# A change to a kernel

A Trainium2 kernel in Tile. Each change is traced through the code before it is run; then its result is given, and at the end why.

## The inputs

From the reference program:

~~~python
D_MODEL = 1024
BATCH = 1
SEQ = 1024
DEPTH = 2
N_CONV_LAYERS = DEPTH // 2
N_ATTN_LAYERS = DEPTH - N_CONV_LAYERS
N_HEADS = 8
HEAD_DIM = D_MODEL // (2 * N_HEADS)
V_HEAD_DIM = 2 * HEAD_DIM
CONV_WIDTH = 31
FFN_CONV_WIDTH = 3
D_FF = ((8 * D_MODEL // 3 + 255) // 256) * 256
N_BUCKETS = 32
MAX_DISTANCE = 128
MAX_EXACT = N_BUCKETS // 2
Q_BLOCK = 128
EPS = 1e-6
kernel_name = "yoco_conformer_diffattn_hybrid"
_drawn_inputs = setup_inputs
def setup_inputs(seed: int = 0) -> dict:
    key = jax.random.key(seed)
    ks = jax.random.split(key, 25)
    f32 = jnp.float32
    def nrm(k, shape, s):
        return jax.random.normal(k, shape, f32) * s
    D, F, H, A, Bn = D_MODEL, D_FF, N_HEADS, N_CONV_LAYERS, N_ATTN_LAYERS
    return {
        "x": nrm(ks[0], (BATCH, SEQ, D), 1.0),
        "c": nrm(ks[1], (BATCH, D), 1.0),
        "mod_w": nrm(ks[2], (DEPTH, D, 6 * D), D ** -0.5),
        "mod_b": nrm(ks[3], (DEPTH, 6 * D), 0.02),
        "norm_g": 1.0 + nrm(ks[4], (DEPTH, 4, D), 0.05),
        "cm_w1": nrm(ks[5], (A, D, 2 * D), D ** -0.5),
        "cm_b1": nrm(ks[6], (A, 2 * D), 0.02),
        "cm_dw": nrm(ks[7], (A, CONV_WIDTH, D), CONV_WIDTH ** -0.5),
        "cm_dwb": nrm(ks[8], (A, D), 0.02),
        "cm_ln_g": 1.0 + nrm(ks[9], (A, D), 0.05),
        "cm_ln_b": nrm(ks[10], (A, D), 0.02),
        "cm_w2": nrm(ks[11], (A, D, D), D ** -0.5),
        "cm_b2": nrm(ks[12], (A, D), 0.02),
        "kv_norm_g": 1.0 + nrm(ks[13], (D,), 0.05),
        "w_k": nrm(ks[14], (D, H * 2 * HEAD_DIM), D ** -0.5),
        "w_v": nrm(ks[15], (D, H * V_HEAD_DIM), D ** -0.5),
        "w_q": nrm(ks[16], (Bn, D, H * 2 * HEAD_DIM), D ** -0.5),
        "lam": nrm(ks[17], (Bn, 4, HEAD_DIM), 0.1),
        "subln_g": 1.0 + nrm(ks[18], (Bn, V_HEAD_DIM), 0.05),
        "w_o": nrm(ks[19], (Bn, H * V_HEAD_DIM, D), (H * V_HEAD_DIM) ** -0.5),
        "rel_bias": nrm(ks[20], (N_BUCKETS, H), 0.5),
        "ffn_w_in": nrm(ks[21], (DEPTH, D, 2 * F), D ** -0.5),
        "ffn_dw": nrm(ks[22], (DEPTH, FFN_CONV_WIDTH, 2 * F), FFN_CONV_WIDTH ** -0.5),
        "ffn_dwb": nrm(ks[23], (DEPTH, 2 * F), 0.02),
        "ffn_w_out": nrm(ks[24], (DEPTH, F, D), F ** -0.5),
    }
def setup_inputs(seed=0):
    import zlib
    import numpy as np
    out = dict(_drawn_inputs(seed))
    spreads = {}
    factors = {'cm_b1': 4.677, 'cm_ln_b': 3.483, 'lam': 3.822, 'ffn_dwb': 3.51}
    for name, (base, spread) in spreads.items():
        noise = np.random.default_rng([zlib.crc32(name.encode()), seed]).standard_normal(out[name].shape)
        drawn = base * np.exp(spread * noise) if base else spread * noise
        out[name] = __import__('jax').numpy.asarray(drawn.astype(out[name].dtype))
    for name, factor in factors.items():
        out[name] = (out[name] * factor).astype(out[name].dtype)
    return out
~~~

## The kernel

This version passes the check below. Parts that the changes do not touch are left out, as marked.

~~~python
import itertools
import math
from contextlib import ExitStack
import numpy as np
import concourse.bass as bass
import concourse.tile as tile
from concourse import mybir
from concourse.masks import make_identity
from concourse._compat import with_exitstack
F32 = mybir.dt.float32
F32R = mybir.dt.float32r
I32 = mybir.dt.int32
AF = mybir.ActivationFunctionType
ALU = mybir.AluOpType
AX = mybir.AxisListType
P = 128
S = 1024
D = 1024
KC = D // P
NT = 4
HALF = 512
NH = 8
HD = 64
F = 2816
FC = F // P
CW = 31
HIST = CW - 1
EPS = 1e-6
LINIT = 0.8 - 0.6 * math.exp(-0.3)
NEG = -1e30
NRAW = 3
NW = 2
NS2 = 3
NHT = 8
NDG = 2
NXT = 2
NTAP = 3
NSG = 1
TA, TB = 7, 0
P1, P2, P3, P4 = 1, 1, 0.7, 1
BPOS = [6]
BMID = 4
GPOS = 2
XB = 0
SQA, SQB = 0, 8
NCB, CBE = 44, 60
MB = 10
AE, BE = 52, 52
FBN, WOP = 54, 6
ZB0 = 2
GW = 384
PARTS = [(0, 8), (8, 16), (16, 22)]
PARTS_LAST = [(0, 6), (6, 12), (12, 18), (18, 22)]
COLS = {}
NCOL0 = 2 * 6 * 8 + 2 * 4 * 8
_n = 0
for _name, _w in [("modb", 2 * 6 * 8), ("normg", 2 * 4 * 8), ("kvg", 8), ("b1", 16), ("dw", CW * 8),
                  ("dwb", 8), ("lng", 8), ("lnb", 8), ("fdw", 2 * 3 * 44), ("fdwb", 2 * 44), ("subg", 1)]:
# ... lines 59 to 65 stand in the diff
QS = 10
TOK = (1, 6, 2, 5, 3, 7, 4)
BANK = {1: 0, 2: 0, 6: 1, 5: 2, 3: 2, 7: 3, 4: 3}
OPEN = (1, 6, 5, 7)
BSRC = {1: (0, 0), 2: (0, 1), 3: (1, 1)}
TSRC = {5: (0, 0), 4: (0, 1), 7: (1, 0), 6: (1, 1)}
ASRC = {1: 0, 7: 1, 2: 2, 4: 3, 5: 4, 6: 5, 3: 6}
def interleave(main, *others):
    state = [[g, n, a, b, 0] for g, n, a, b in others]
    step = 0
    for _ in main:
        step += 1
        for st in state:
            g, n, a, b, done = st
            want = n if step >= b else int(n * max(0, step - a) / (b - a))
            while st[4] < want:
                if next(g, "end") == "end":
                    st[4] = 10 ** 9
                else:
                    st[4] += 1
    for st in state:
        for _ in st[0]:
            pass
def drain(g):
    for _ in g:
        pass
@with_exitstack
def trunk(ctx: ExitStack, tc: tile.TileContext, x, mw, cols, grow, w1, w2, wk, wv, wq, wo, win, wout, relb, onehot, lamr, out):
    nc = tc.nc
    V, A, G, T = nc.vector, nc.scalar, nc.gpsimd, nc.tensor
    dma = nc.sync.dma_start
    PSUM = bass.MemoryType.PSUM
    cst = ctx.enter_context(tc.tile_pool(name="cst", bufs=1))
    dr = ctx.enter_context(tc.tile_pool(name="dr", bufs=1, space=bass.MemoryType.DRAM))
    hT = ctx.enter_context(tc.tile_pool(name="hT", bufs=NHT))
    front = ExitStack()
    fc = front.enter_context(tc.tile_pool(name="fc", bufs=1))
    wp = front.enter_context(tc.tile_pool(name="wp", bufs=NW))
    big = front.enter_context(tc.tile_pool(name="big", bufs=1))
    pu = front.enter_context(tc.tile_pool(name="pu", bufs=2, space=PSUM))
    py = front.enter_context(tc.tile_pool(name="py", bufs=4, space=PSUM))
    pm = front.enter_context(tc.tile_pool(name="pm", bufs=2, space=PSUM))
    uid = [0]
    def nm(s):
        uid[0] += 1
        return f"{s}_{uid[0]}"
# ... lines 112 to 118 left out
        return pool.tile([P, 512], F32, tag=tag, name=nm(name or "P" + tag))
# ... lines 120 to 122 left out
    G.memset(ones, 1.0)
    crow = fc.tile([P, D], F32, name="crow")
    dma(out=crow, in_=grow[1].broadcast_to([P, D]))
    sv0 = cst.tile([P, NCOL0], F32, name="sv0")
    dma(out=sv0, in_=cols[:, 0:NCOL0])
# ... lines 128 to 149 left out
    def wsplit(src, mk=None):
        raw = wp.tile([P, 1024], F32, tag="raw", bufs=NRAW, name=nm("raw"))
        dma(out=raw, in_=src)
        plan["debt"] += plan["pool"]
        e = V
        if plan["debt"] >= 1.0:
            plan["debt"] -= 1.0
            e = G
        if mk is not None:
# ... lines 159 to 172 left out
    def hpair():
        return hT.tile([P, 512], F32R, tag="h", name=nm("hT")), hT.tile([P, 512], F32R, tag="l", name=nm("hT"))
# ... lines 175 to 185 left out
    def tokmm(act, wsrc, nh, evac, rows_in_turn=False, post=None):
# ... lines 187 to 196 left out
        if rows_in_turn:
            ws = [wsplit(wsrc(nh, pr)) for pr in range(n // 2)]
            for t in range(NT):
# ... lines 200 to 202 left out
                if post is not None:
# ... lines 204 to 206 left out
        for pr in range(n // 2):
            w = wsplit(wsrc(nh, pr))
            for f in (2 * pr, 2 * pr + 1):
# ... lines 210 to 214 left out
        if post is not None:
# ... lines 216 to 222 left out
    ALL = slice(0, D)
    def halfcols(nh):
        return slice(nh * 512, (nh + 1) * 512)
# ... lines 226 to 231 left out
    def transposing(xn, res, *outs, keep=None):
        for k in range(KC):
            ps = pbank(pm, "m")
            for t in range(NT):
                T.transpose(ps[:, t * P:(t + 1) * P], xn[t][:, k * P:(k + 1) * P], ident)
            for r, (mk, scale, shift) in zip(res, outs):
                hf = s2('hf')
                if shift is None:
                    A.activation(hf, ps, AF.Copy, scale=scale[:, k:k + 1])
                else:
                    A.activation(hf, ps, AF.Identity, bias=shift[:, k:k + 1], scale=scale[:, k:k + 1])
                if keep is not None:
                    dma(out=keep[k // 2][:, (k % 2) * 512:(k % 2 + 1) * 512], in_=hf)
                hi, lo = mk()
                V.tensor_copy(hi, hf)
                V.tensor_tensor(out=lo, in0=hf, in1=hi.bitcast(F32), op=ALU.subtract)
                r.append((hi, lo))
            yield
    def transposed(xn, mk, scale, shift):
        res = []
        drain(transposing(xn, [res], (mk, scale, shift)))
# ... lines 253 to 264 left out
    def load_late(y, src):
        xt = s4()
        G.tensor_copy(xt[0:1, 0:1], y[0:1, 0:1])
        dma(out=xt, in_=src)
# ... lines 269 to 288 left out
        dma(out=raw, in_=mw[l, v, k])
# ... lines 290 to 301 left out
    def mod_scale(l, v, g, r):
        yield from mod_col(l, v, r)
        mod_gain(l, g, r)
    def gate_row(l, v, g, r, gdr=None):
        m = sm(8)
        yield from mod_col(l, v, m)
        V.tensor_tensor(out=m, in0=m, in1=col("normg", (l * 4 + g) * 8, 8), op=ALU.mult)
        if gdr is None:
            gdr = dr.tile([1, D], F32, name=nm("gdr"))
        dma(out=gdr[0].rearrange("(k p) -> p k", p=P), in_=m)
        if r is not None:
# ... lines 313 to 317 left out
    def chain(*gs):
        for g in gs:
            yield from g
    xd = [[dr.tile([P, D], F32, name=f"xd{i}_{t}") for t in range(2 * NT)] for i in range(3)]
    def ffn(l, half, hT, y, gn, ss2, parts=PARTS, last=None):
        def wsrc(part):
            return lambda nh, pr: wout[l, nh, (part[0] // 2) + pr]
        for ip, part in enumerate(parts):
# ... lines 326 to 352 left out
            for nh in range(2):
                def evac(t, nh, ps):
                    sl = slice(nh * 512, (nh + 1) * 512)
# ... lines 356 to 359 left out
                def post(t, nh):
                    gated(y, t, nh, gn, ss2, G if last and nh == 1 else None)
# ... lines 362 to 364 left out
                yield from tokmm(gts, wsrc(part), nh, evac, last is not None and nh == 1 and end, post if end else None)
# ... lines 366 to 374 left out
    def glu(cv, half, c, psa, psg):
# ... lines 376 to 378 left out
        if half == 0:
            G.memset(u[:, 0:HIST], 0.0)
# ... lines 381 to 386 left out
    def conv(cv, c, u, res, csum, ntap, pool, tag):
# ... lines 388 to 402 left out
        if c == 1:
            G.tensor_tensor(out=csum, in0=res[0], in1=acc, op=ALU.add)
        elif c > 1:
            G.tensor_tensor(out=csum, in0=csum, in1=acc, op=ALU.add)
        yield
    def lnorm_stats(cs_, csum, npool, out):
# ... lines 409 to 411 left out
        for k in range(KC):
            V.scalar_tensor_tensor(out=cs_[k], in0=psm, scalar=-1.0 / D, in1=cs_[k], op0=ALU.mult, op1=ALU.add)
            if k < npool:
                sq = csum if k == 0 else s2()
                A.activation(sq, cs_[k], AF.Square)
                if k > 0:
                    G.tensor_tensor(out=csum, in0=csum, in1=sq, op=ALU.add)
# ... lines 419 to 431 left out
    def lnorm_silu(cs_, y, mk, res, pool=()):
        for k in range(KC):
            (G if k in pool else V).tensor_tensor(out=cs_[k], in0=cs_[k], in1=y, op=ALU.mult)
# ... lines 435 to 441 left out
    s_m0, sh_m0, s_f0, sh_f0, s_m1, sh_m1, s_f1, sh_f1 = [c8(f"mod{n}") for n in range(8)]
# ... lines 443 to 457 left out
    cv_open = ExitStack()
    cv = cv_open.enter_context(tc.tile_pool(name="cv", bufs=1))
# ... lines 460 to 472 left out
    trA = transposing(load_x(0), [hTs[0]], (hpair, s_m0, sh_m0))
# ... lines 474 to 497 left out
    for c in range(KC):
# ... lines 499 to 503 left out
        if mm is not None:
            nxt.append(glu(cv, 0, c + 2, *mm))
        drain(g)
        if c == XB:
            drain(transposing(load_x(1), [hTs[1]], (gpair, s_m0, sh_m0)))
# ... lines 509 to 512 left out
    dma(out=b2, in_=grow[0].broadcast_to([P, D]))
    def w2_half(half, zs, between=(), also=iter(())):
# ... lines 515 to 520 left out
        for nh in range(2):
            for _ in tokmm(zs, lambda nh, pr: w2[nh, pr], nh, evac, post=post):
# ... lines 523 to 531 left out
    drain(lnorm_silu(cA, rA[0], hpair, zA, (2, 5, 7)))
# ... lines 533 to 536 left out
    hA = transposed(xn, hpair, s_f0, sh_f0)
    cB, rB = [], []
    sumB = cv.tile([P, 512], F32, tag='csum', name='sumB')
    def conv_b():
        for c in range(KC):
            yield from conv(cv, c, us[c], cB, sumB, TB, pm, "m")
        yield from lnorm_stats(cB, sumB, SQB, rB)
    yA, ssA = ytiles("yf"), sm(8)
    f = ffn(0, 0, hA, yA, gn_f0, ssA)
# ... lines 546 to 549 left out
    xnA = residual(yA, ssA, 0, lambda t: xd[0][t], lambda t: xd[1][t])
    qd = [[dr.tile([P, 2, 512], F32, name=f"qd{h}_{half}") for half in range(2)] for h in range(NH)]
    kd = [dr.tile([P, 2, S], F32, name=f"kd{h}") for h in range(NH)]
    vd = [dr.tile([NT, P, 2, D], F32, name=f"vd{half}") for half in range(2)]
    od = [[dr.tile([P, 512], F32, name=f"od{h}_{half}") for half in range(2)] for h in range(NH)]
    rbt = cst.tile([P, NH], F32, name="rbt")
    G.memset(rbt, 0.0)
    G.memset(rbt[32:64, :], NEG)
    dma(out=rbt[0:32, :], in_=relb)
    zcol = cst.tile([P, 1], F32, name="zcol")
    G.memset(zcol, 0.0)
    gd = []
    def strips():
        oh = s4()
        dma(out=oh[:, 0:GW], in_=onehot)
        for h in range(NH):
# ... lines 566 to 568 left out
            T.matmul(ps[:, 0:GW], lhsT=lh[:, 0:P], rhs=oh[:, 0:GW], start=True, stop=True)
            st = s2()
            V.tensor_copy(st[:, 0:GW], ps[:, 0:GW])
            V.tensor_scalar(st[:, 0:GW], st[:, 0:GW], st[:, 0:1], None, op0=ALU.subtract)
            g = dr.tile([P * GW], F32, name=f"gd{h}")
            dma(out=g.rearrange("(p w) -> p w", w=GW), in_=st[:, 0:GW])
            gd.append(g)
            yield
    def qkv(half, hq, hkv, also_q=iter(()), also_v=iter(())):
        def stored(ps, scale, dst):
            hl = big.tile([P, 1024], F32R, tag="yf", bufs=4, name=nm("hl"))
            hi, lo = hl[:, 0:512], hl[:, 512:1024]
            if scale is None:
                A.copy(hi, ps)
                V.tensor_tensor(out=lo, in0=ps, in1=hi.bitcast(F32), op=ALU.subtract)
            else:
                A.activation(hi, ps, AF.Copy, scale=scale)
                V.scalar_tensor_tensor(out=lo, in0=ps, scalar=scale, in1=hi.bitcast(F32), op0=ALU.mult, op1=ALU.subtract)
            dma(out=dst, in_=hl.bitcast(F32).rearrange("p (l t) -> p l t", l=2))
        for h in range(NH):
            next(also_q, None)
            ps = pbank(pu, "u")
            featmm(ps, [wsplit(wq[h])], hq)
            stored(ps, 0.125, qd[h][half])
        for h in range(NH):
            ps = pbank(pu, "u")
            featmm(ps, [wsplit(wk[h])], hkv)
            stored(ps, None, kd[h][:, :, half * 512:(half + 1) * 512])
        def evac(t, nh, ps):
            sl = slice(nh * 512, (nh + 1) * 512)
            stored(ps, None, vd[half][t][:, :, sl])
        for nh in range(2):
            for _ in tokmm(hkv, lambda nh, pr: wv[nh, pr], nh, evac):
                next(also_v, None)
        drain(also_v)
    def two_heads(xn):
        res = [], []
        return transposing(xn, res, (hpair, s_m1, sh_m1), (gpair, col("kvg", 0, 8), None)), *res
    trA, hqA, hkvA = two_heads(xnA)
    hB_in = w2_half(1, zB, also=trA)
    cv_open.close()
    plan['pool'] = P2
    hB = []
    qkv(0, hqA, hkvA, strips(), transposing(hB_in, [hB], (hpair, s_f0, sh_f0)))
    lmt = s4()
    dma(out=lmt[:, 0:256], in_=lamr.broadcast_to([P, 256]))
# ... lines 615 to 624 left out
    def attn(at, half, ssq):
        nkb_all = (half + 1) * NT
        pend = []
        for h in range(NH):
            K = at.tile([P, 2, 512], F32R, tag="K", name=nm("K"))
            Vh = [at.tile([P, NT, P], F32R, tag=f"V{hl}", name=nm("V")) for hl in range(2)]
            BT = at.tile([P, 256], F32, tag="BT", name=nm("BT"))
            for hl in range(2):
                dma(out=K.bitcast(F32)[hl * 64:(hl + 1) * 64], in_=kd[h][:, hl, 0:512].rearrange("(c d) t -> d c t", c=2))
                dma(out=Vh[hl].bitcast(F32), in_=vd[0][:, :, hl, h * P:(h + 1) * P].rearrange("k p e -> p k e"))
            skew = gd[h][P - 1:P - 1 + P * (GW - 1)].rearrange("(p w) -> p w", w=GW - 1)
            dma(out=BT, in_=skew[:, 0:256])
            for pr in range(2):
                at_a = []
                Q = at.tile([P, 2, 2, 256], F32R, tag="Q", name=nm("Q"))
                for hl in range(2):
                    for dup in range(2):
                        dma(out=Q.bitcast(F32)[dup * 64:(dup + 1) * 64, :, hl, :],
                            in_=qd[h][half][:, hl, pr * 256:(pr + 1) * 256].rearrange("(c d) t -> d c t", c=2))
                for tq in range(2):
                    if tq == 1 and pend:
                        pend.pop()()
                    tl = 2 * pr + tq
# ... lines 648 to 659 left out
                    for c in range(2):
# ... lines 661 to 663 left out
                        for a, b in segs:
                            ps = pbank(pm, "m", "Psc")
                            for hl in range(2):
                                T.matmul(ps[:, 0:b - a], lhsT=Q[:, c, hl, tq * P:(tq + 1) * P], rhs=K[:, c, a:b],
# ... lines 668 to 692 left out
                nkb = half * NT + 2 * pr + 2
                po = pbank(pm, "m", "Pav")
                for g0 in range(0, nkb, 4):
                    g1 = min(g0 + 4, nkb)
                    ah = at.tile([P, 4, 256], F32R, tag="ah", name=nm("ah"))
                    al = at.tile([P, 4, 256], F32R, tag="al", name=nm("al"))
                    for tq in range(2):
                        ge = min(g1, nkb - 1 + tq)
                        n = ge - g0
                        sl = slice(tq * P, (tq + 1) * P)
# ... lines 703 to 708 left out
                        if ge < g1:
                            G.memset(ah.bitcast(F32)[:, n:n + 1, sl], 0.0)
                            G.memset(al.bitcast(F32)[:, n:n + 1, sl], 0.0)
# ... lines 712 to 716 left out
                o = at.tile([P, 256], F32, tag='o', name=nm('o'))
                A.copy(o, po[:, 0:256])
                dma(out=od[h][half][:, pr * 256:(pr + 1) * 256], in_=o)
                sq = at.tile([P, 256], F32, tag='sq', name=nm('sq'))
                A.activation(sq, po[:, 0:256], AF.Square)
                def sums(h=h, pr=pr, sq=sq):
                    pq = pbank(pm, "m", "Psq")
                    for t in range(2):
                        T.matmul(pq[:, t:t + 1], lhsT=sq[:, t * P:(t + 1) * P], rhs=ones[:, 0:1], start=True, stop=True,
                                 skip_group_check=True)
                    i = h * NT + 2 * pr
                    V.tensor_copy(ssq[:, i:i + 2], pq[:, 0:2])
                pend.append(sums)
                yield
        for p in pend:
            p()
    NAT = NH * 6
    def wo_norm(ssq):
        V.tensor_scalar(ssq, ssq, 1.0 / (2 * HD), EPS, op0=ALU.mult, op1=ALU.add)
        return newton(ssq, sm(NH * NT), sm(NH * NT))
    def diagonals(dg, y):
        V.tensor_tensor(out=dg.rearrange("p (t q) -> p t q", q=P), in0=ident[:, None, :].broadcast_to([P, NT, P]),
                        in1=y[:, :, None].broadcast_to([P, NT, P]), op=ALU.mult)
    def wo_pre(half, yn, mk, act):
        for h in range(NH):
            if h % 2 == 0:
                o2 = big.tile([P, 1024], F32, tag="ym", bufs=4, name=nm("o2"))
                for i in range(2):
                    dma(out=o2[:, i * 512:(i + 1) * 512], in_=od[h + i][half])
            o = o2[:, (h % 2) * 512:(h % 2 + 1) * 512]
            dg = s2("dg")
            diagonals(dg, yn[:, h * NT:(h + 1) * NT])
            ps = pbank(pm, "m")
            T.matmul(ps, lhsT=ones, rhs=dg, start=True, stop=True)
            V.scalar_tensor_tensor(out=o, in0=o, scalar=subg, in1=ps, op0=ALU.mult, op1=ALU.mult)
            hi, lo = mk()
            split(hi, lo, o)
            act.append((hi, lo))
            yield
    def wo_half(half, act, gn, also=iter(())):
        y, ss2 = ytiles("ym"), sm(8)
        def evac(t, nh, ps):
            A.copy(y[t][:, halfcols(nh)], ps)
        def post(t, nh):
            gated(y, t, nh, gn, ss2)
        for nh in range(2):
            for _ in tokmm(act, lambda nh, pr: wo[nh, pr], nh, evac, post=post):
                if nh == 1:
                    next(also, None)
                    next(also, None)
        drain(also)
# ... lines 768 to 774 stand in the diff
    def blocks(t):
        return t.rearrange("p (k two j) -> p two k j", two=2, j=P)
    def sums_t(j, u, v, st):
        dma(out=u, in_=wout[1, 0, j])
        dma(out=v, in_=wout[1, 1, j])
        yield
        u0, u1, v0, v1 = u[:, 0:512], u[:, 512:1024], v[:, 0:512], v[:, 512:1024]
        for o, a, b in ((u0, v0, u0), (v0, v1, v0), (v1, v1, u0), (u1, u1, v1)):
            G.tensor_tensor(out=o, in0=a, in1=b, op=ALU.subtract)
            yield
        st(ftd[j][0], u)
        st(ftd[j][1], v)
    def sums_s(q, x, y, s, st):
        dma(out=y, in_=win[1, q + FC])
        yield
        (x0, x1), (y0, y1) = [[blocks(t)[:, i] for i in range(2)] for t in (x, y)]
        s_ = s.rearrange("p (k j) -> p k j", j=P)
        G.tensor_tensor(out=s_, in0=y0, in1=y1, op=ALU.add)
        yield
        G.tensor_tensor(out=y0, in0=x0, in1=y0, op=ALU.subtract)
        yield
        G.tensor_tensor(out=x0, in0=s_, in1=x0, op=ALU.subtract)
        yield
        G.tensor_tensor(out=x1, in0=x1, in1=x0, op=ALU.subtract)
        st(sxd[q], x)
        st(syd[q], y)
        st(s1d[q], s)
        yield
    def front_sums(js, qs):
        def p4():
            return pre_.tile([P, 1024], F32, tag="p4", bufs=NPRE, name=nm("p4"))
        held = []
        def st(out, in_):
            held.append((out, in_))
        def flush(n):
            while len(held) > n:
                o, i = held.pop(0)
                dma(out=o, in_=i)
        for j in js:
            g = sums_t(j, p4(), p4(), st)
            next(g)
            flush(0)
            yield
            yield from g
        for q in qs:
            x = p4()
            dma(out=x, in_=win[1, q])
            g = sums_s(q, x, p4(), pre_.tile([P, 512], F32, tag="p2", bufs=NPRE // 2, name=nm("p2")), st)
            next(g)
            flush(0)
# ... lines 825 to 831 stand in the diff
    gn_m1 = grow_tile()
    plan['pool'] = P3
    f = ffn(0, 1, hB, yB, gn_f0, ssB)
    interleave(itertools.islice(f, 60), (attn(at, 0, ssqA), NAT, 0, AE),
               (chain(gate_row(1, 2, 1, gn_m1, gd_m1), mod_scale(1, 4, 2, s_f1), mod_col(1, 3, sh_f1),
                       gate_row(1, 5, 3, None, gd_f1)), 32, 0, 60), (front_sums(range(FC // 2), range(QS, FC)), 5 * (FC // 2) + 6 * (FC - QS), 0, 60))
    ynA = wo_norm(ssqA)
    actA = []
    alongside(f, wo_pre(0, ynA, gpair, actA))
# ... lines 841 to 849 stand in the diff
    ab = att.enter_context(tc.tile_pool(name="ab", bufs=1, reuse_waits="tile"))
    psc = att.enter_context(tc.tile_pool(name="psc", bufs=2, space=PSUM, reuse_waits="tile"))
    ptr = att.enter_context(tc.tile_pool(name="ptr", bufs=1, space=PSUM, reuse_waits="tile"))
    pav = att.enter_context(tc.tile_pool(name="pav", bufs=1, space=PSUM, reuse_waits="tile"))
    pf = att.enter_context(tc.tile_pool(name="pf", bufs=1, space=PSUM, reuse_waits="tile"))
# ... lines 855 to 865 stand in the diff
    def bsm(n):
        return back.tile([P, n], F32, tag=f"sm{n}", bufs=6, name=nm("sm"))
    def bank(name="P"):
        return bpool[0].tile([P, 512], F32, tag="b", bufs=8, name=nm(name))
    def bnewton(v, n):
        y, t = bsm(n), bsm(n)
        return newton(v, y, t)
    def brms(ss, n):
        V.tensor_scalar(ss, ss, 1.0 / D, EPS, op0=ALU.mult, op1=ALU.add)
        return bnewton(ss, n)
    bplan = {"pool": 0.0, "debt": 0.0}
    def eng():
        bplan["debt"] += bplan["pool"]
        if bplan["debt"] >= 1.0:
            bplan["debt"] -= 1.0
            return G
        return V
    def split_by(hi, lo, src, e):
        A.copy(hi, src)
        e.tensor_tensor(out=lo, in0=src, in1=hi.bitcast(F32), op=ALU.subtract)
    def loaded(src, mk, e=None):
        r = b2k("raw")
        dma(out=r, in_=src)
        pr = mk()
        split_by(*pr, r, e or eng())
        return pr
    def bsquare(src, acc):
        junk = back.tile([P, 1024], mybir.dt.bfloat16, tag="s", bufs=NSS, name=nm("junk"))
        A.activation(junk[:, 0:src.shape[1]], src, AF.Square, accum_out=acc)
    H = {p: [] for p in range(1, 8)}
    H[1], H[2] = hA[0::2], hA[1::2]
    v4 = lambda t: t.rearrange("p (k j) -> p k j", j=P)
    fdx = [dr.tile([P, D], F32, name=f"fdx{q}") for q in range(FC)]
    class First:
        def __init__(self):
            self.u, self.pairs, self.raws = 0, {}, {}
        def load(self, q):
            if q < FC:
                x = b4k("rx")
                dma(out=x, in_=win[1, q])
                self.raws[q] = x
        def prep(self, q, e=None):
            if q >= FC:
                return
            x = self.raws[q]
            for i in range(2):
                hi, lo = wpair()
                src = blocks(x)[:, i]
                split_by(v4(hi), v4(lo), src, e or G)
                self.pairs[q, i] = hi, lo
        def sums(self, q):
            x = self.raws.pop(q)
            if q < QS:
                yield from sums_s(q, x, b4k("ry"), b2k("S"), lambda o, i: store(o, i, 2))
        def unit(self, mk):
            q, i = divmod(self.u, 2)
            self.u += 1
            if q >= FC:
                return
            if i == 0:
                self.ps, self.x = mk(), b4k("X")
            hi, lo = self.pairs.pop((q, i))
            ps = self.ps
            for j in range(4):
                ah, al = H[1 + i][j]
                w, v = hi[:, j * P:(j + 1) * P], lo[:, j * P:(j + 1) * P]
                T.matmul(ps, lhsT=w, rhs=ah, start=(i == 0 and j == 0), stop=False, skip_group_check=True)
                T.matmul(ps, lhsT=w, rhs=al, start=False, stop=False, skip_group_check=True)
                T.matmul(ps, lhsT=v, rhs=ah, start=False, stop=(j == 3), skip_group_check=True)
            A.copy(self.x[:, (1 - i) * 512:(2 - i) * 512], ps)
            if i == 1:
                store(fdx[q], self.x)
    first = First()
    bg = []
    waiting = []
    now = [None]
    def store(out, in_, steps=1):
        if now[0] is None:
            dma(out=out, in_=in_)
        else:
            waiting.append((now[0] + steps, out, in_))
    def stores(step):
        now[0] = step
        due = [w for w in waiting if step is None or w[0] <= step]
        waiting[:] = [w for w in waiting if step is not None and w[0] > step]
        for _, o, i in due:
            dma(out=o, in_=i)
    def tick(n=1):
        for _ in range(n):
            while bg and next(bg[0], "end") == "end":
                bg.pop(0)
    NTL = NH * NT
# ... lines 958 to 983 stand in the diff
            for half in range(2):
                dma(out=Vh[hl].bitcast(F32)[:, half * NT:(half + 1) * NT, :],
                    in_=vd[half][:, :, hl, h * P:(h + 1) * P].rearrange("k p e -> p k e"))
        VV[h] = Vh
    def scores(i, c):
        h, tl = divmod(i, NT)
        n = (NT + tl + 1) * P
        K, Q = KQ[h]
        ps = psc.tile([P, 1024], F32, tag="sc", name=nm("Psc"))
        for a, b in ((0, 512), (512, max(n, 768))):
            for hl in range(2):
                T.matmul(ps[:, a:b], lhsT=Q[c][:, hl * 512 + tl * P:hl * 512 + (tl + 1) * P], rhs=K[c][:, a:b],
                         start=(hl == 0), stop=(hl == 1))
        SC[i, c] = ps
    def maxima(i):
        h, tl = divmod(i, NT)
        n = (NT + tl + 1) * P
        mx = bsm(2)
        for c in range(2):
            p = ab.tile([P, 1024], F32, tag=f"p{c}", bufs=4 - 2 * c, name=nm("p"))
            V.tensor_tensor_reduce(out=p[:, 0:n], in0=SC.pop((i, c))[:, 0:n], in1=BW[h % 2][:, 1024 - n:1024], scale=-1.0,
                                   scalar=3e38, op0=ALU.add, op1=ALU.min, accum_out=mx[:, c:c + 1])
            PT[i, c] = p
        MX[i] = mx, bsm(1)
    def exps(i):
        n = (NT + i % NT + 1) * P
        mx, r1 = MX[i]
        for c in range(2):
            p = PT[i, c]
            A.activation(p[:, 0:n], p[:, 0:n], AF.Exp, bias=mx[:, c:c + 1], scale=-1.0,
                         accum_out=r0[:, i:i + 1] if c == 0 else r1)
    def difference(i):
        n = (NT + i % NT + 1) * P
        mx, r1 = MX.pop(i)
        V.reciprocal(r1, r1)
        V.scalar_tensor_tensor(out=r1, in0=r0[:, i:i + 1], scalar=neglam, in1=r1, op0=ALU.mult, op1=ALU.mult)
        p, p1 = PT[i, 0], PT.pop((i, 1))
        V.scalar_tensor_tensor(out=p[:, 0:n], in0=p1[:, 0:n], scalar=r1, in1=p[:, 0:n], op0=ALU.mult, op1=ALU.add)
    def turned(i):
        h, tl = divmod(i, NT)
        pr, tq = divmod(tl, 2)
        ah, al = AV[pr]
        nb = NT + tl + 1
        pt = ptr.tile([P, 1024], F32, tag="tr", name=nm("Ptr"))
        p = PT.pop((i, 0))
        for kb in range(nb):
            T.transpose(pt[:, kb * P:(kb + 1) * P], p[:, kb * P:(kb + 1) * P], ident)
        A.copy(ah[:, 0:nb, tq * P:(tq + 1) * P], v4(pt[:, 0:nb * P]))
        TR[i] = pt
    def turned_lo(i):
        h, tl = divmod(i, NT)
        pr, tq = divmod(tl, 2)
        nb = NT + tl + 1
        ah, al = AV[pr]
        sl = slice(tq * P, (tq + 1) * P)
        V.tensor_tensor(out=al[:, 0:nb, sl], in0=v4(TR.pop(i)[:, 0:nb * P]), in1=ah.bitcast(F32)[:, 0:nb, sl], op=ALU.subtract)
    def values(h, pr):
        ah, al = AV[pr]
        nkb = NT + 2 * pr + 2
        po = pav.tile([P, 512], F32, tag="av", name=nm("Pav"))
        Vh = VV[h]
        for kb in range(nkb):
            T.matmul(po[:, 0:256], lhsT=Vh[0][:, kb, :], rhs=ah[:, kb, :], start=(kb == 0), stop=False, skip_group_check=True)
            T.matmul(po[:, 0:256], lhsT=Vh[0][:, kb, :], rhs=al[:, kb, :], start=False, stop=False, skip_group_check=True)
# ... lines 1048 to 1054 stand in the diff
    def squares(po, sq):
        for t in range(2):
            T.matmul(po[:, 256 + t:257 + t], lhsT=sq[:, t * P:(t + 1) * P], rhs=ones[:, 0:1], start=True, stop=True,
                     skip_group_check=True)
    def fbank():
        return pf.tile([P, 512], F32, tag="f", name=nm("Pf"))
    def more(i):
        if i < 4 or i > 32 or i % 2 == 1:
            one_more(fbank)
        tick(2)
    def one_more(mk):
        first.unit(mk)
        if first.u % 2 == 0:
            q = first.u // 2
            if q < FC:
                first.load(q + 1)
                first.prep(q)
# ... lines 1072 to 1078 stand in the diff
    first.load(1)
    first.prep(0)
    bg.append(first.sums(0))
    pairs = {}
    for i in range(NTL + 5):
        if i % NT == 1 and i // NT + 1 < NH:
            load_kq(i // NT + 1)
        if i % NT == 0 and i < NTL:
            load_v(i // NT)
        stores(i)
        if i < NTL:
            maxima(i)
        if 0 <= i - 2 < NTL:
            turned(i - 2)
        if i < NTL:
            exps(i)
        if i + 1 < NTL:
            scores(i + 1, 0)
            scores(i + 1, 1)
        t = i - 3
        if i % 2 == 0 and 0 <= t < NTL:
            pairs[t] = values(t // NT, (t % NT) // 2)
        if t - 1 in pairs:
            squares(*pairs[t - 1])
        more(i)
        if 0 <= i - 2 < NTL:
            turned_lo(i - 2)
        if 0 <= i - 1 < NTL:
            difference(i - 1)
        if t - 1 in pairs:
            V.tensor_copy(ss[:, t - 2:t], pairs.pop(t - 1)[0][:, 256:258])
    stores(None)
    v = bsm(NTL)
    V.scalar_tensor_tensor(out=v, in0=r0, scalar=2.0 * HD * EPS, in1=r0, op0=ALU.mult, op1=ALU.mult)
    V.tensor_tensor(out=v, in0=ss, in1=v, op=ALU.add)
# ... lines 1114 to 1119 stand in the diff
    def row_pair(src):
        res = []
        for nh in range(2):
            t = w2k("gn")
            dma(out=t, in_=src[:, nh * 512:(nh + 1) * 512].broadcast_to([P, 512]))
            res.append(t)
        return res
    def bresidual(y, ts, ss2, n2, xin, xout, norm=True):
        n = len(ts)
        ss = bsm(n)
        V.tensor_tensor(out=ss, in0=ss2[:, ts[0]:ts[0] + n], in1=ss2[:, n2 + ts[0]:n2 + ts[0] + n], op=ALU.add)
        r = brms(ss, n)
        yield
        s1 = bsm(n)
        for i, t in enumerate(ts):
            for nh in range(2):
                xt = b2k("xt")
                dma(out=xt, in_=xin(t)[:, halfcols(nh)])
                a = y[t][:, halfcols(nh)]
                V.scalar_tensor_tensor(out=a, in0=a, scalar=r[:, i:i + 1], in1=xt, op0=ALU.mult, op1=ALU.add)
                if not norm:
                    dma(out=xout(t)[:, halfcols(nh)], in_=a)
            if norm:
                dma(out=xout(t), in_=y[t])
                bsquare(y[t], s1[:, i:i + 1])
            yield
        if norm:
            r = brms(s1, n)
            for i, t in enumerate(ts):
                V.tensor_scalar(y[t], y[t], r[:, i:i + 1], None, op0=ALU.mult)
            yield
    gn = b4k("gn")
    dma(out=gn, in_=gd_m1.broadcast_to([P, D]))
    act = []
    def wo_act():
        h = len(act)
        o, dg = b2k("o"), b2k("dg")
        dma(out=o, in_=od[h][1])
        diagonals(dg, yn[:, h * NT:(h + 1) * NT])
        ps = bank("Pn")
        T.matmul(ps, lhsT=ones, rhs=dg, start=True, stop=True)
        V.scalar_tensor_tensor(out=o, in0=o, scalar=subs, in1=ps, op0=ALU.mult, op1=ALU.mult)
        act.append(opair())
        split_by(*act[-1], o, V)
    y, ss2 = [b4k("y") for _ in range(NT)], bsm(8)
    def wo_weights(nh, pr):
        raw = b4k("wo")
        dma(out=raw, in_=wo[nh, pr])
        res = [wpair(), wpair()]
        for i in range(2):
            split_by(*res[i], raw[:, i * 512:(i + 1) * 512], G if i else V)
# ... lines 1171 to 1185 left out
    for nh in range(2):
        ps = [bank("Py") for _ in range(NT)]
        for pr in range(4 if nh == 0 else 2):
            w = wo_weights(nh, pr)
            for f in range(2):
                if len(act) < NH:
                    wo_act()
                for t in range(NT):
                    wo_mm(ps, t, 2 * pr + f, w[f])
            tick(2)
        if nh == 0:
            for t in range(NT):
                wo_post(t, nh, ps)
    w = [wo_weights(1, pr) for pr in (2, 3)]
    for t in range(NT):
        for f in range(4, NH):
            wo_mm(ps, t, f, w[f // 2 - 2][f % 2])
        wo_post(t, 1, ps)
        tick(1)
    for _ in range(2):
        one_more(bank)
    for ts in ((0, 1), (2, 3)):
        one_more(bank)
        one_more(bank)
        drain(bresidual(y, ts, ss2, NT, lambda t: xd[1][NT + t], lambda t: xd[2][NT + t]))
    def bsub(o, a, b, e=None):
        (e or V).tensor_tensor(out=o, in0=a, in1=b, op=ALU.subtract)
    for kp in range(4):
        z = b4k("Z")
        dma(out=z, in_=hfd[kp])
        z1, z2 = z[:, 0:512], z[:, 512:1024]
        zz = [b2k("zz"), b2k("zz")]
        for two in range(2):
            k = 2 * kp + two
            ps = bank("Pt")
            for t in range(NT):
                T.transpose(ps[:, t * P:(t + 1) * P], y[t][:, k * P:(k + 1) * P], ident)
            A.activation(zz[two], ps, AF.Identity, bias=sh_f1[:, k:k + 1], scale=s_f1[:, k:k + 1])
        def put(i, src):
            pr = opair()
            split_by(*pr, src, V)
            H[i].append(pr)
        bsub(z1, zz[0], z1)
        bsub(zz[0], zz[1], zz[0])
        put(3, zz[1])
        bsub(zz[1], zz[1], z1)
        put(6, zz[1])
        bsub(z2, z2, zz[1])
        put(5, z1)
        put(7, zz[0])
        put(4, z2)
        for _ in range(3):
            one_more(bank)
        tick(2)
    while first.u < 2 * FC:
# ... lines 1241 to 1246 stand in the diff
        dma(out=dst[0][:, 0:512], in_=g0[:, 0:512])
        dma(out=dst[1], in_=g1)
        a, b = b2k("S"), b2k("S")
        G.tensor_tensor(out=a, in0=g0[:, 512:1024], in1=g1[:, 512:1024], op=ALU.add)
        yield
        bsub(b, a, g0[:, 0:512], G)
        yield
        bsub(g0[:, 512:1024], g0[:, 0:512], g0[:, 512:1024], G)
        dma(out=dst[0][:, 512:1024], in_=g0[:, 512:1024])
        yield
        c = b2k("S")
        bsub(c, g1[:, 0:512], b, G)
        for i, t in enumerate((a, b, c)):
            dma(out=dst[2 + i], in_=t)
    G0 = {}
    def ffn_done(q, X, Y):
        ts = []
        for ch, src in ((q, X), (q + FC, Y)):
            w = [col("fdw", (3 + j) * 44 + ch) for j in range(3)]
            t = b4k("tap")
            A.activation(t, src, AF.Identity, bias=col("fdwb", 44 + ch), scale=w[2])
            yield
            V.scalar_tensor_tensor(out=t[:, 1:], in0=src[:, 0:1023], scalar=w[1], in1=t[:, 1:], op0=ALU.mult, op1=ALU.add)
            yield
            V.scalar_tensor_tensor(out=t[:, 2:], in0=src[:, 0:1022], scalar=w[0], in1=t[:, 2:], op0=ALU.mult, op1=ALU.add)
            yield
            ts.append(t)
        tg, tv = ts
        A.activation(tg, tg, AF.Silu)
        yield
        V.tensor_tensor(out=tv, in0=tg, in1=tv, op=ALU.mult)
        yield
        if q % 2 == 0:
            G0[q] = tv
        else:
            yield from prep_s(G0.pop(q - 1), tv, fad[q // 2])
    steps = [(q + d, p) for q in range(FC + 1) for d, p in ((0, 6), (-1, 4), (0, 5), (0, 7), (0, 3)) if 0 <= q + d < FC]
    srcs, prs, outs, banks = {}, {}, {}, {}
    made = 0
    def fprep(q, p):
        if p == 6:
            X, Y, S = b4k("sx"), b4k("sy"), b2k("S1")
            dma(out=X, in_=sxd[q])
            dma(out=S, in_=s1d[q])
            dma(out=Y, in_=syd[q])
            srcs[q] = {6: blocks(X)[:, 0], 3: blocks(X)[:, 1], 7: blocks(Y)[:, 0], 4: blocks(Y)[:, 1], 5: v4(S)}
            x = b4k("X")
# ... lines 1294 to 1298 left out
    for at_, (q, p) in enumerate(steps):
# ... lines 1300 to 1303 left out
        X, Y = outs[q]
        if p == 6:
            banks[q, 0] = bank("Pf")
            Y = outs[q][1] = b4k("Y")
# ... lines 1308 to 1338 left out
    def pre(t, nh):
# ... lines 1340 to 1343 left out
    def fin(t, nh):
        bg.append(pre(t, nh))
# ... lines 1346 to 1371 left out
    def tevac(p, t, ps):
        o, a, f = EV[p]
        if a is None:
# ... lines 1375 to 1377 left out
        if f is not None:
# ... lines 1379 to 1381 left out
    for p in TOK:
# ... lines 1383 to 1386 left out
        for j in range(jm):
            if (p, j) == (TOK[0], n - 1 - LAT):
# ... lines 1389 to 1391 left out
                y += [b4k("y") for _ in range(8)]
# ... lines 1393 to 1409 left out
def _tables():
    d = 255 - np.arange(GW)
# ... lines 1412 to 1415 left out
    oh = np.zeros((P, GW), np.float32)
    oh[bucket[d >= 0], np.arange(GW)[d >= 0]] = 1.0
# ... lines 1418 to 1422 left out
def kernel(**inputs):
    import concourse.bacc as _bacc
    from concourse.bass_utils import run_bass_kernel_spmd as _run
# ... lines 1426 to 1461 left out
    return r.results[0]["out_0_dram"].reshape(1, S, D)
~~~

## The check

Each version is built for the chip and then run in the instruction-level simulator with its race detector on. The run must end, and the outputs must be finite and agree with the reference within bounds. A version can fail by a data race, a semaphore race, a deadlock, NaN or inf, wrong values, a read of memory that it has not written, or a refusal by the build. The simulator fills memory that was never written with NaN and refuses most reads of bytes that still belong to an earlier tile. Tile gives a tile its slot at its first write; tiles of one tag take their slots in the order in which the code first writes them, while other ready work may be reordered; a deadlock over slots is found when the kernel is built. The race detector takes semaphore waits and drains, with what follows from them, as order. Queue order serves between TensorE's matmuls and transposes, except in the row-tile case below; on another engine it does not order a compute instruction's write after an earlier compute instruction's read, whatever the distance. It also counts as data races, when nothing orders them, two engines on one PSUM bank and 32-partition quadrant, reads included; two matmuls from different row tiles of one tiling mode into one bank and quadrant; and two Pool instructions in which different Q7 cores both read or both write the same 16 partitions, the cores being counted from each operand's start partition. A wait on an engine's compute instruction covers its earlier compute instructions. Most reads of SBUF or PSUM bytes last written under another tensor's name are refused, padding included.

## Change 1, to the kernel above

~~~diff
--- before.py
+++ after.py
@@ -59,7 +59,7 @@
     COLS[_name] = _n
     _n += _w
 NCOL = _n
-NWS, NSS, NQ, NHS = 12, 6, 13, 40
+NWS, NSS, NQ, NKQ, NHS = 10, 6, 6, 8, 40
 LA = 5
 LAT = 4
 NPRE = 4
@@ -768,7 +768,8 @@
         return residual(y, ss2, half, lambda t: xd[1][t], lambda t: xd[2][t])
     subg = cst.tile([P, 1], F32, name="subg")
     V.tensor_scalar(subg, col("subg"), 1.0 - LINIT, None, op0=ALU.mult)
-    at = front.enter_context(tc.tile_pool(name="at", bufs=1))
+    first_half = front.enter_context(ExitStack())
+    at = first_half.enter_context(tc.tile_pool(name="at", bufs=1))
     ftd = [[dr.tile([P, D], F32, name=f"ftd{j}_{i}") for i in range(2)] for j in range(FC // 2)]
     sxd, syd = [[dr.tile([P, D], F32, name=f"{n}{q}") for q in range(FC)] for n in ("sxd", "syd")]
     s1d = [dr.tile([P, 512], F32, name=f"s1d{q}") for q in range(FC)]
@@ -825,7 +826,7 @@
             yield
             yield from g
         flush(0)
-    pre_ = front.enter_context(tc.tile_pool(name="pre", bufs=1))
+    pre_ = first_half.enter_context(tc.tile_pool(name="pre", bufs=1))
     gd_m1, gd_f1 = [dr.tile([1, D], F32, name=f"gdrow{n}") for n in range(2)]
     yB, ssB = ytiles("yf"), sm(8)
     ssqA = at.tile([P, NH * NT], F32, tag="ssq", name="ssqA")
@@ -841,9 +842,33 @@
     xnB = residual(yB, ssB, 1, lambda t: xd[0][t], lambda t: xd[1][t])
     trB, hqB, hkvB = two_heads(xnB)
     xnA = wo_half(0, actA, gn_m1, trB)
+    first_half.close()
+    kqp = ctx.enter_context(tc.tile_pool(name="kqp", bufs=1, side="right", reuse_waits="tile"))
+    strips_ = ctx.enter_context(ExitStack())
+    bwp = strips_.enter_context(tc.tile_pool(name="bwp", bufs=1, side="right", reuse_waits="tile"))
+    KQ = {}
+    BW = [bwp.tile([P, 1024], F32, name=f"BW{i}") for i in range(2)]
+    for b in BW:
+        G.memset(b[:, 0:768], 0.0)
+    def kq_tile():
+        return kqp.tile([P, 1024], F32R, tag="kq", bufs=NKQ, name=nm("kq"))
+    def load_kq(h):
+        K = [kq_tile(), kq_tile()]
+        Q = [kq_tile(), kq_tile()]
+        for c in range(2):
+            rows = slice(c * HD, (c + 1) * HD)
+            for i in range(2):
+                dma(out=Q[c].bitcast(F32)[i * HD:(i + 1) * HD, :], in_=qd[h][1][rows].rearrange("p l t -> p (l t)"))
+                dma(out=K[c].bitcast(F32)[i * HD:(i + 1) * HD, :], in_=kd[h][rows, i, :])
+        skew = gd[h][P - 1:P - 1 + P * (GW - 1)].rearrange("(p w) -> p w", w=GW - 1)
+        dma(out=BW[h % 2][:, 768:1024], in_=skew[:, 0:256])
+        KQ[h] = K, Q
+    def then_kq(g):
+        load_kq(0)
+        yield from g
     hA = []
     hfd = [dr.tile([P, D], F32, name=f"hfd{j}") for j in range(4)]
-    qkv(1, hqB, hkvB, also_v=transposing(xnA, [hA], (hpair, s_f1, sh_f1), keep=hfd))
+    qkv(1, hqB, hkvB, also_v=then_kq(transposing(xnA, [hA], (hpair, s_f1, sh_f1), keep=hfd)))
     front.close()
     back = ctx.enter_context(tc.tile_pool(name="back", bufs=1, reuse_waits="tile"))
     att = ExitStack()
@@ -855,11 +880,21 @@
     opool, bpool = [None], [None]
     def b2k(name="s"):
         return back.tile([P, 512], F32, tag="s", bufs=NSS, name=nm(name))
+    nq = [None]
     def b4k(name="q", dt=F32):
+        if nq[0] is not None:
+            nq[0] += 1
+            if nq[0] % (NQ + NKQ) >= NQ:
+                return kqp.tile([P, 1024], dt, tag="kq", bufs=NKQ, name=nm(name))
         return back.tile([P, 1024], dt, tag="q", bufs=NQ, name=nm(name))
     def w2k(name="w", dt=F32):
         return back.tile([P, 512], dt, tag="w", bufs=NWS, name=nm(name))
+    nw = [None]
     def wpair():
+        if nw[0] is not None:
+            nw[0] += 1
+            if nw[0] % (NWS // 2 + NHT) >= NWS // 2:
+                return hpair()
         return w2k("wh", F32R), w2k("wl", F32R)
     def opair():
         return [opool[0].tile([P, 512], F32R, tag="o", bufs=NHS, name=nm("op")) for _ in range(2)]
@@ -958,26 +993,12 @@
     r0 = ab.tile([P, NTL], F32, name="r0")
     subs = back.tile([P, 1], F32, name="subs")
     V.tensor_scalar(subs, subg, math.sqrt(2.0 * HD), None, op0=ALU.mult)
-    BW = [ab.tile([P, 1024], F32, name=f"BW{i}") for i in range(2)]
-    for b in BW:
-        G.memset(b[:, 0:768], 0.0)
-    KQ, VV, SC, PT, MX, TR = {}, {}, {}, {}, {}, {}
+    VV, SC, PT, MX, TR = {}, {}, {}, {}, {}
     AV = [[ab.tile([P, 6 + 2 * pr, 256], F32R, name=f"a{k}{pr}") for k in range(2)] for pr in range(2)]
     for pr in range(2):
         for a in AV[pr]:
             G.memset(a.bitcast(F32)[:, 5 + 2 * pr, 0:P], 0.0)
     ss = ab.tile([P, NTL], F32, name="ss")
-    def load_kq(h):
-        K = [b4k("K", F32R), b4k("K", F32R)]
-        Q = [b4k("Q", F32R), b4k("Q", F32R)]
-        for c in range(2):
-            rows = slice(c * HD, (c + 1) * HD)
-            for i in range(2):
-                dma(out=Q[c].bitcast(F32)[i * HD:(i + 1) * HD, :], in_=qd[h][1][rows].rearrange("p l t -> p (l t)"))
-                dma(out=K[c].bitcast(F32)[i * HD:(i + 1) * HD, :], in_=kd[h][rows, i, :])
-        skew = gd[h][P - 1:P - 1 + P * (GW - 1)].rearrange("(p w) -> p w", w=GW - 1)
-        dma(out=BW[h % 2][:, 768:1024], in_=skew[:, 0:256])
-        KQ[h] = K, Q
     def load_v(h):
         Vh = [ab.tile([P, 8, P], F32R, tag=f"V{hl}", bufs=2, name=nm("V")) for hl in range(2)]
         for hl in range(2):
@@ -1048,7 +1069,7 @@
             T.matmul(po[:, 0:256], lhsT=Vh[1][:, kb, :], rhs=ah[:, kb, :], start=False, stop=(kb == nkb - 1), skip_group_check=True)
         o = b2k("o")
         A.copy(o[:, 0:256], po[:, 0:256])
-        store(od[h][1][:, pr * 256:(pr + 1) * 256], o[:, 0:256])
+        store(od[h][1][:, pr * 256:(pr + 1) * 256], o[:, 0:256], 2)
         sq = b2k("sq")
         A.activation(sq[:, 0:256], po[:, 0:256], AF.Square)
         return po, sq
@@ -1072,7 +1093,6 @@
                 bg.append(first.sums(q))
     inorder = tc.manual_schedule()
     inorder.__enter__()
-    load_kq(0)
     first.load(0)
     scores(0, 0)
     scores(0, 1)
@@ -1114,6 +1134,8 @@
     yn = bnewton(v, NTL)
     inorder.__exit__(None, None, None)
     att.close()
+    strips_.close()
+    nq[0] = NQ - 1
     opool[0] = ctx.enter_context(tc.tile_pool(name="op", bufs=1, reuse_waits="tile"))
     bpool[0] = ctx.enter_context(tc.tile_pool(name="bp", bufs=1, space=PSUM, reuse_waits="tile"))
     bplan["pool"] = 0.4
@@ -1241,6 +1263,7 @@
         one_more(bank)
     while bg:
         tick()
+    nw[0] = -1
     fad = [[dr.tile([P, D], F32, name=f"fad{j}_{i}") for i in range(2)]
            + [dr.tile([P, 512], F32, name=f"fad{j}_{i}") for i in range(2, 5)] for j in range(FC // 2)]
     def prep_s(g0, g1, dst):
~~~

### Trace

1. The hunks in order.
- Constants: NWS 12→10, NQ 13→6, new NKQ=8. Tags "w" and "q" of `back` lose slots.
- `at` and `pre_` move into the stack `first_half`, closed after `wo_half(0, ...)`.
- New pools `kqp` (tag "kq", 8×4 KiB) and `bwp` (BW0, BW1, 4 KiB each) on the right side, opened while `front` is open. The `BW` memsets and `load_kq` move here. `then_kq` puts `load_kq(0)` into `also_v` of `qkv(1, ...)`.
- `b4k` alternates between "q" and "kq" once `nq[0]` is set. `wpair` alternates between "w" and `hpair` (hT tags "h", "l") once `nw[0]` is set.
- The old `BW`, `load_kq` and the call `load_kq(0)` are removed.
- The store of `o` is delayed 2 steps instead of 1.
- `strips_.close()` and `nq[0] = NQ - 1` follow `att.close()`. `nw[0] = -1` follows the `first` loop.

2. Is `load_kq(0)` traced after its DRAM sources are written? A generator body starts at its first `next`. In `qkv`, `next(also_v, None)` stands in the V loop, after `stored(ps, 0.125, qd[h][half])` and `stored(ps, None, kd[h][:, :, half * 512:(half + 1) * 512])` for all eight h. So `qd[0][1]` and both halves of `kd[0]` are written earlier in the trace (half 0 in `qkv(0, ...)`). `gd[0]` comes from `strips()`, stepped 8 times in `qkv(0)`, which reaches all eight yields. `vd` is not read by `load_kq`. All sources exist.

3. Is anything of `at` or `pre_` used after `first_half.close()`? `ssqA` lies in `at`. `wo_norm(ssqA)` returns `newton(ssq, sm(..), sm(..))`, and `ynA` is consumed in `alongside(f, wo_pre(0, ynA, gpair, actA))`, before the close. `interleave` ends by draining every side generator, so `attn` and `front_sums` finish, including the last `flush(0)`. `qkv(1)` uses `big`, `wp`, `pu` and `s2`. The definitions of `s2`, `sm` and `gpair` are left out; they are called before `at` exists, so they cannot draw from it.

4. Are the `BW` bytes written under their name? `G.memset(b[:, 0:768], 0.0)` covers 0:768 of both tiles. `BW[0][:, 768:1024]` comes from `load_kq(0)` and `BW[1]` from `load_kq(1)` at i=1. `maxima` reads `[:, 1024 - n:1024]` with n = 640…1024: BW0 at i=0..3, BW1 at i=4..7. `load_kq(2)` at i=5 overwrites BW0 after maxima(3), a tracked write-after-read. The memsets are GpSimd writes to SBUF on two different tiles, both starting at partition 0, so each core writes its own partitions. `strips_.close()` comes after maxima(31).

5. Do 8 "kq" slots suffice in attention? Each head takes 4 tiles. Head 0 holds slots 0-3 and head 1 (i=1) takes the other four. Head 2 loads at i=5. The last read of head 0 is `scores(3, c)` at i=2, so its slots are free. Head 7 loads at i=25, and head 5 was last read by scores(23) at i=22. No load waits on a later instruction.

6. Do 6 "q" slots suffice in attention? The old count was 13 with 8 for K and Q, leaving 5 at the peak; now there are 6. The users are rx, ry and X.
- Start: rx0, rx1; i=0: X0, then ry0 on tick; i=1: second unit, rx2. That is 5.
- X0 is stored at i=2. `sums(0)` reaches `st(sxd[q], x)` on its fifth `next`, in the tick of i=2, so with delay 2 rx0 and ry0 are stored at `stores(4)`.
- i=2: X1 reuses X0's slot or takes the sixth. `sums(1)` follows in `bg` and takes ry1 at about i=2 or 3.
- i=3: rx3 is loaded. Live are rx0, ry0, rx1, ry1, rx2 and X1, which makes 6, so rx3 is the seventh.

7. Step 6 needs the exact timing of ry1. `sums_s` yields five times. Ticks are 2 per step: i=0 nexts 1-2, i=1 nexts 3-4, i=2 next 5 (stores queued, due 4), then next 6 ends `sums(0)` and the `while` starts `sums(1)`, so ry1 is written at i=2. The placement of `bg.append(first.sums(q))` at q=1 is at i=1. At i=2 X1 is written before the tick, after `stores(2)` issued X0's store. So rx0, ry0, rx1, rx2, X1 and ry1 are live: 6. At i=3 `one_more` finishes X1 (store due 4) and `first.load(3)` issues the rx3 DMA on the sync queue. No slot is released until `stores(4)`, whose DMAs are traced later on the same queue.

8. Does this agree with the passing code? There, at i=3, heads 0 and 1 were allocated: 8 + 7 = 15 > 13. But head 0 was last read at i=2, so 4 slots were free at i=3, giving 4 + 7 = 11 ≤ 13. At i=2 the count was 8 + 6 = 14 > 13, and ry1 waited only for `scores(3, ·)`, traced earlier in step 2, which released head 0. The old sharing therefore covered this peak. In the new code head 0's slots belong to "kq", and `nq[0]` is still None, so `b4k` cannot use them.

9. Can the stores pass the rx3 load? This region lies between `inorder = tc.manual_schedule()` and its exit, named as in-order. If the sync queue keeps trace order, `dma(out=x, in_=win[1, 3])` waits for a "q" slot, and the releases of rx0, ry0 and X1 are the DMAs of `stores(4)` behind it. rx1 and ry1 are released only by stores queued at i=4 or later. rx2 is held until `sums(2)`. That is a cycle over slots. Whether a manual schedule allows reordering is left as a doubt. Lines 1072 to 1078 are partly shown, and `q = first.u // 2` in `one_more` fixes q: at i=3 `first.u` = 4, q = 2, load(3). The count stands.

10. Remaining places.
- The `o` delay: "s" has 6 slots. At even i, o and sq are taken, sq is freed at i+1 and o at i+2; with S tiles, about 4 are live.
- After attention, `nq` starts at 5, so calls give 6..13 → "kq" and 14..19 → "q", 14 slots in all against 13 before. `gn` goes to "kq".
- `wpair` with `nw`: values 0-4 → "w" (10 tiles), 5-12 → `hpair`. `hA` in hT is last read by `first.unit`, all traced before `nw[0] = -1`.
- NWS=10: `wo_weights(1, 2)` and `(1, 3)` hold 8 tiles. Prepared `first.pairs` may hold 4 more, 12 in all, equal to the old constant. After 19 units in attention (i=0..3, odd 5..33, and 34..36: 4+15+3 = 22 units), u is even, so `prep(11)` holds two pairs, 4 tiles, unless the `tick` lines left out consume them. If both pairs are still held then, 8 + 4 = 12 > 10: the fourth weight pair needs two slots. The order of `wo_mm` is t outer, and later units of `first` depend on hA, their prepared pairs, an X tile and a bank. Outside the manual region those units may be moved ahead, which frees slots, provided their X tile and bank are obtainable. This is a second, possible shortage.
- Space: the total cannot be formed from the printed lines.

11. Weighing. Data sources, names and engines of the moved loads close at steps 2 to 5. The strongest finding is the seventh live "q" tile at i=3 against NQ=6, with every release traced after the waiting load in the in-order region. The possible 12 "w" tiles against 10 is a second candidate, outside the manual region. The forecast is a deadlock over slots, found at build. The doubt is whether the scheduler lets the `stores(4)` DMAs go ahead of the blocked load.

Verdict before the run: it deadlocks (chance of passing: 35 in 100).

### Result

The version deadlocked.

~~~text
DeadlockException: Deadlock detected!
Tile rx_2517_13358 (needed by I-13359, InstDMACopy from kernel.py::940) is waiting for a slot of tag 'q' of pool 'back' (bufs=6); all of that tag's slots are held by X_2507_13297, rx_2464_13146, rx_2467_13158, rx_2494_13255, ry_2482_13207, ry_2508_13312.
If the tiles on a line above must be live at the same time, raise bufs= for their tag or give some of them another tag.
  line 1482, in kernel: with tile.TileContext(nc) as tc:
~~~

## Trying a fix

Steps 6, 7 and 9 found this fault: the message's `rx_2517_13358` is rx3, and its six holders under `bufs=6` are X1, rx0, rx1, rx2, ry0 and ry1. A repair must store rx0 and ry0 before rx3's load without another slot, so the delay in `sums` is shortened.

~~~diff
--- before.py
+++ after.py
@@ -952,5 +952,5 @@
             x = self.raws.pop(q)
             if q < QS:
-                yield from sums_s(q, x, b4k("ry"), b2k("S"), lambda o, i: store(o, i, 2))
+                yield from sums_s(q, x, b4k("ry"), b2k("S"), store)
         def unit(self, mk):
             q, i = divmod(self.u, 2)
~~~

With the default delay of 1, `stores(3)` issues the stores of rx0 and ry0 before rx3's load, leaving five live. The next peak is i=7: rx2, rx3, rx4, X2, ry2 and ry3, exactly six, and `stores(8)` frees three. No space is added. The risk lies after attention: twelve "w" tiles against 10, if both prepared pairs are still held, needs matmuls of later t to go ahead, and the q/kq rotation meets left-out lines. Chance of passing: 66 in 100.

The patched version passed the check.

The run confirms that `store`'s default delay cures the slot fault; it gives up one step between a sum and its store. "must store rx0 and ry0" is too strong: one freed slot, or a seventh, satisfies the count. "needs matmuls of later t" is too: units 22 and 23 of `first` could free "w" pairs. `wo_mm` is left out, so the "w" reading is a guess. The patched version was not run on a chip.

## Why change 1 failed

The rule, from the message: tiles that live together must fit their tag's bufs. A releasing store traced behind the waiting load on the same queue does not help inside `tc.manual_schedule()`; the two runs bear this out, as the repair changes only the step at which these stores are traced. Before the change the delay was the same, but head 0's four freed K and Q slots belonged to "q": 4 + 7 = 11 against 13.

On a chip. The build stops while the instructions are being ordered, so no program exists and nothing reaches a chip.

The trace in hindsight. Step 7 decided it, and step 8 named the old protection correctly.

Step 10 says "After 19 units in attention"; the count is 4 + 15 + 3 = 22, as its own bracket gives. Step 9 calls lines 1072 to 1078 partly shown; the hunk prints all seven, `bg.append(first.sums(q))` among them. Step 6 says that the old 13 slots left 5 at the peak; at i=3 head 0's four were free, so 9 were left, as the count in step 8 implies. Step 10 speaks of `tick` lines left out; `tick` is printed, and it only steps the generators in `bg`.

The result settles the doubt of steps 9 and 11: the `stores(4)` DMAs did not pass the blocked load. Step 9 had assumed that order. The second candidate, 12 "w" tiles against 10, did not stop the patched version, which keeps `NWS` = 10; it rested on left-out lines and was a miscount: three `one_more(bank)` calls ahead of `wo_weights(1, 2)` leave one prepared pair, 8 + 2 = 10.

To carry over. When a shared pool tag is split and its bufs cut, recount each tag's live tiles step by step through the manually scheduled loop, counting a tile as live until its last use, a delayed store included. Inside such a loop, check that a releasing use on the same queue is traced before the first write that needs the slot.
